# A change to a kernel

A Trainium2 kernel in raw Bass. Each change is traced through the code before it is run; then its result is given, and at the end why.

## The inputs

From the reference program:

~~~python
D_MODEL = 1024
BATCH = 1
SEQ = 256
DEPTH = 2
HEAD_DIM = 64
MLA_HEADS = D_MODEL // 2 // HEAD_DIM
MLA_NOPE = 64
MLA_ROPE = 32
MLA_QK = MLA_NOPE + MLA_ROPE
MLA_V = HEAD_DIM
Q_LORA = 3 * D_MODEL // 8
KV_LORA = D_MODEL // 4
ROPE_THETA = 10000.0
Q_BLOCK = 128
DIL_HEADS = D_MODEL // 2 // HEAD_DIM
DIL_HD = HEAD_DIM
DIL_PATTERNS = ((128, 1), (512, 4), (2048, 16))
DIL_Q_BLOCK = 64
N_BUCKETS = 32
MAX_DIST = 1024
MIX_WIDTH = MLA_HEADS * MLA_V + DIL_HEADS * DIL_HD
IN_SPLITS = (Q_LORA, KV_LORA, MLA_ROPE, DIL_HEADS * DIL_HD, DIL_HEADS * DIL_HD, DIL_HEADS * DIL_HD)
IN_WIDTH = sum(IN_SPLITS)
D_FF = 2816
CONV_W = 3
EPS = 1e-6
GRID_W = 64
CTX_LEN = 256
ATTN_W = D_MODEL // 2
N_Q_HEADS = ATTN_W // HEAD_DIM
N_KV_HEADS = max(1, N_Q_HEADS // 4)
GQA_GROUP = N_Q_HEADS // N_KV_HEADS
KV_W = N_KV_HEADS * HEAD_DIM
ROPE_AXIS_DIM = HEAD_DIM // 2
FOURIER_W = D_MODEL // 4
FOURIER_GROUPS = 4
FOURIER_GROUP_DIM = FOURIER_W // FOURIER_GROUPS
HYENA_BANDS = 16
def setup_inputs(seed=0):
    out = dict(first_inputs(seed))
    for name, value in second_inputs(seed + 1).items():
        if name != "x":
            out[name + "_2"] = value
    return out
def setup_inputs(seed=0):
    import zlib
    import numpy as np
    out = dict(_drawn_inputs(seed))
    spreads = {}
    factors = {'attn_norm': 7.655,
     'g_cq': 8.0,
     'g_ckv': 8.0,
     'g_mla_q': 8.0,
     'g_mla_k': 8.0,
     'g_dil_q': 8.0,
     'g_dil_k': 8.0,
     'conv_b': 5.238,
     'g_pre_mix_2': 3.54,
     'g_post_mix_2': 16.594,
     'g_post_ffn_2': 20.339,
     'g_q_2': 8.0,
     'g_k_2': 8.0,
     'b_hy_conv_2': 30.431,
     'hy_b1_2': 6.263,
     'hy_fr1_2': 8.0,
     'hy_b2_2': 4.174,
     'hy_fr2_2': 8.0,
     'b_ffn_conv_2': 7.129,
     'g_pre_ffn_2': 3.62}
    for name, (base, spread) in spreads.items():
        noise = np.random.default_rng([zlib.crc32(name.encode()), seed]).standard_normal(out[name].shape)
        drawn = base * np.exp(spread * noise) if base else spread * noise
        out[name] = jnp.asarray(drawn.astype(out[name].dtype))
    for name, factor in factors.items():
        out[name] = (out[name] * factor).astype(out[name].dtype)
    return out
~~~

## The kernel

This version passes the check below. Parts that the changes do not touch are left out, as marked.

~~~python
from contextlib import ExitStack
import numpy as np
import concourse.bass as bass
from concourse import mybir
F32 = mybir.dt.float32
I32 = mybir.dt.int32
FR = mybir.dt.float32r
ALU = mybir.AluOpType
ACT = mybir.ActivationFunctionType
AX_X = mybir.AxisListType.X
P = 128
SEQ, D, L = 256, 1024, 2
KD = D // P
NT = SEQ // P
HEADS, HD, MQK, ROPE = 8, 64, 96, 32
# ... lines 16 to 28 left out
SLOTS = 4
CH = 2048
TOEP = 384
PIECES = 3
# ... lines 33 to 39 left out
COL = {}
_at = 0
for _n, _r in COLS:
    COL[_n] = _at
    _at += _r
NCOLS = _at
NGRP = (NCOLS + P - 1) // P
def constants():
# ... lines 48 to 77 left out
    hot = np.zeros((33, 512))
    hot[buck, np.arange(512)] = 1.0
    cnt = (n <= 64) * 1 + ((n % 4 == 0) & (n <= 256)) * 1 + ((n % 16 == 0) & (n <= 1024)) * 1
    hot[32] = np.where(cnt > 0, np.log(np.maximum(cnt, 1)), -1e30)
# ... lines 82 to 89 left out
def build(nc, A, out, known):
# ... lines 91 to 93 left out
    def sem(name):
        return ctx.enter_context(nc.semaphore(name))
    with ctx:
        ring = sb("ring", [P, SLOTS, CH])
        xs = sb("xs", [P, 4, D])
# ... lines 99 to 102 left out
        colp = sb("colp", [P, NGRP * P])
        ident = sb("ident", [P, P])
# ... lines 105 to 115 left out
        eps_col = sb("eps_col", [P, 4])
        root = sb("root", [P, 16])
# ... lines 118 to 121 left out
        csil = sb("csil", [P, 8, 32])
# ... lines 123 to 146 left out
        stage = w_at(8192, NGRP, P)
        toep = w_at(0, HEADS, TOEP)
        rcs = w_at(3072, 2, NT, 16)
# ... lines 150 to 185 left out
        V_full = sem("V_full")
        V_free = sem("V_free")
# ... lines 188 to 192 left out
        cond_silu = sem("cond_silu")
# ... lines 194 to 207 left out
        ident_in = sem("ident_in")
# ... lines 209 to 211 left out
        ones_written = sem("ones_written")
# ... lines 213 to 220 left out
        rows_in = sem("rows_in")
        rows_normalised = sem("rows_normalised")
        silu_done = sem("silu_done")
        sine_arg = sem("sine_arg")
        sine_done = sem("sine_done")
        sum_of_squares = sem("sum_of_squares")
        table_in = sem("table_in")
# ... lines 228 to 234 stand in the diff
               "exp_done": exp_done, "ffn_act": ffn_act, "filter_abs": filter_abs, "filter_ready":
               filter_ready, "gain1_in": gain1_in, "gate_cols": gate_cols, "gate_stored": gate_stored, "gate_in": gate_in, "gqa_heads": gqa_heads,
               "head_squares": head_squares, "hyena_out": hyena_out, "hyena_prod": hyena_prod,
               "hyena_u": hyena_u, "ident_in": ident_in, "latent_norm": latent_norm, "mla_heads":
               mla_heads, "modulation_ready": modulation_ready, "ones_written": ones_written,
               "out_stored": out_stored, "head_sums": head_sums, "probs_ready": probs_ready, "residual_updated":
# ... lines 241 to 248 stand in the diff
        used = sem("chunk_used")
        count = {}
        marks = {}
        def mark(cat, *key, by=1):
            count[cat] = count.get(cat, 0) + by
            marks[(cat,) + key] = count[cat]
            if cat in ("V_free", "S_free"):
                marks[(cat,) + key] = marks[("n", cat[0]) + key] + 1
            return by
        def at(cat, *key):
            return known.get((cat,) + key, 1)
        def bank(kind, *key):
            n = known.get(("n", kind) + key, 0)
            return (PSV if kind == "V" else PSS)[:, n % 4, :]
        gate_dram = nc.dram_tensor("gate_scratch", [L, 32, P], F32, kind="Internal").ap()
        tab_dram = nc.dram_tensor("bias_scratch", [HEADS, 512], F32, kind="Internal").ap()
# ... lines 265 to 273 left out
        def col(name, k, rows=P):
            c = COL[name] + k
            return colp[0:rows, c:c + 1]
# ... lines 277 to 281 left out
        first_piece = {}
# ... lines 283 to 381 left out
        relb = ones33[0:33, 0:HEADS]
        hot = w_at(13568, 512)[0:33, :]
        tabrow = w_at(17792, 512)[0:HEADS, :]
        invf = w_at(14080, 16)
        sarg = view(S2, 0, 2, NT, 16)
# ... lines 387 to 410 left out
        def units_block1():
            u = []
            for h in range(8):
                r = slice(64 * (h % 2), 64 * (h % 2) + 64)
                u.append(dict(scores=[(dT[r, h // 2, t * P:(t + 1) * P], dT[r, 4 + h // 2, :], slice(t * SEQ, (t + 1) * SEQ))
                                      for t in range(NT)],
                              bias=[toep[:, h, P:P + SEQ], toep[:, h, 0:SEQ]], nseg=2, half=True,
                              pv=[(dvh[:, k, h, :], t, k, k) for t in range(NT) for k in range(NT)],
                              dst=(4 + h // 2, slice(SEQ, 512))))
            for h in range(8):
                u.append(dict(scores=[(qkT[0:MQK, h, t * P:(t + 1) * P], qkT[0:MQK, 8 + h, :], slice(t * SEQ, (t + 1) * SEQ))
                                      for t in range(NT)], bias=None, nseg=2, half=False,
                              pv=[(vh[:, k, h, :], t, k, k) for t in range(NT) for k in range(NT)],
                              dst=(h // 2, slice(SEQ, 512))))
            return u
        def units_block2(l):
            u = []
            for t in range(NT):
                for j in range(4):
                    for g in range(2):
                        r = slice(64 * g, 64 * g + 64)
                        u.append(dict(scores=[(bqT[r, j, t * P:(t + 1) * P], bqT[r, 4, :], slice(0, 512))],
                                      bias=None, nseg=1, half=True,
                                      pv=[(bv[:, k, g, :], 0, k, k) for k in range(4)],
                                      dst=(j, slice(t * P, (t + 1) * P))))
            if l == 0:
                for j in range(4):
                    for g in range(2):
                        r = slice(64 * g, 64 * g + 64)
                        u.append(dict(scores=[(bqT[r, j, SEQ + t * P:SEQ + (t + 1) * P], bqT[r, 4, SEQ:512], slice(t * SEQ, (t + 1) * SEQ))
                                              for t in range(NT)], bias=None, nseg=2, half=True,
                                      pv=[(bv[:, 2 + k, g, :], t, k, k) for t in range(NT) for k in range(NT)],
                                      dst=(j, slice(SEQ, 512))))
# ... lines 444 to 450 stand in the diff
                n *= d
            return n
        block = ctx.enter_context(nc.Block())
        @block.tensor
        def _(pe):
# ... lines 456 to 459 left out
            def open_(kind, *key):
                n = nth[kind]
                nth[kind] += 1
                marks[("n", kind) + key] = n
                if n >= 4:
                    pe.wait_ge(FREE[kind], n - 3)
                return (PSV if kind == "V" else PSS)[:, n % 4, :]
            def mm(o, a, b, start=True, stop=True):
                return pe.matmul(o, a, b, start=start, stop=stop, skip_group_check=True)
            def chunk():
# ... lines 470 to 473 left out
                pe.wait_ge(loaded[i % SLOTS], 32 * (i // SLOTS + 1))
# ... lines 475 to 483 left out
            def mm3(o, a, b, start, stop):
                settle(mm(o, a[0], b[0], start, False))
                mm(o, a[0], b[1], False, False)
                return mm(o, a[1], b[0], False, stop)
            def keep_clock(kind, n, width=256):
                b = (PSV if kind == "V" else PSS)[:, nth[kind] % 4, :]
                if n and nth[kind] >= 4:
                    pe.wait_ge(FREE[kind], nth[kind] - 3)
                for _ in range(n):
                    settle(mm(b[:, 0:width], ident[:, :], colp[:, 0:width] if width > P else ident[:, :]))
# ... lines 494 to 501 left out
            def transposes(kind, key, pairs, rows=P):
                b = open_(kind, *key)
                for k, (src, cols) in enumerate(pairs):
                    ins = pe.transpose(b[0:src.shape[-1], cols], src, ident[0:rows, 0:rows])
                    if k < len(pairs) - 1:
                        settle(ins)
                ins.then_inc(FULL[kind], mark(kind + "_full", *key))
# ... lines 509 to 523 left out
            def have_features(ph, tiles, spare=0):
                keep_clock("V", spare)
                pe.wait_ge(feat_split, at("feat_split", ph, tiles[-1]))
# ... lines 527 to 604 left out
            def modulation_step(l, cs, i):
                if i == 0:
                    pe.wait_ge(cond_silu, at("cond_silu", "all"))
# ... lines 608 to 630 left out
            def hyena_filter(l, part):
                ph = ("filter", l)
                hw1, hw2, hw3 = hws[l]
                if part == 0:
                    pe.wait_ge(block2_in, at("block2_in", "all"))
                    mm(open_("V", ph, "h1")[0:64, 0:SEQ], hw1, zt).then_inc(V_full, mark("V_full", ph, "h1"))
                if part == 1:
                    pe.wait_ge(sine_done, at("sine_done", ph, 1))
                    mm(open_("V", ph, "h2")[0:64, 0:SEQ], hw2, h1[0:64, :]).then_inc(V_full, mark("V_full", ph, "h2"))
                if part == 2:
                    pe.wait_ge(sine_done, at("sine_done", ph, 2))
                    for t in range(NT):
                        mm(open_("V", ph, "h3", t), h2[0:64, t * P:(t + 1) * P], hw3).then_inc(V_full, mark("V_full", ph, "h3", t))
                if part == 3:
                    pe.wait_ge(filter_abs, at("filter_abs", ph))
                    accum(open_("V", ph, "hnorm")[:, 0:HYW],
                          [(ones[:, :], habs[:, t, c * HYW:(c + 1) * HYW]) for t in range(NT) for c in range(2)], "V", (ph, "hnorm"))
                if part == 4:
                    pe.wait_ge(filter_ready, at("filter_ready", ph))
                    for f in range(2):
                        b = open_("V", ph, "KF", f)
# ... lines 652 to 654 left out
            def ffn(ph, ntok, tiles, act):
                for j in range(NJ):
                    if ph == ("b1", L - 1) and j in FILTER_AT:
                        hyena_filter(*FILTER_AT[j])
                    for g in range(2):
                        tile_split(ntok, ph, "up", j, g)
                banks = [(t, h, "VS"[t % 2], open_("VS"[t % 2], ph, "down", t, h)) for t in tiles for h in range(2)]
                for (t, h, kind, b), j, w in piece_order(banks, NJ, True):
                    if (t, h) == (0, 0):
                        pe.wait_ge(act_split, at("act_split", ph, j))
                    c, n = slice(t * P, (t + 1) * P), slice(h * 512, (h + 1) * 512)
                    ins = mm3(b[:, :], (hH[:, j % KD, c], hL[:, j % KD, c]), (w[0][:, 0, n], w[1][:, 0, n]), j == 0, j == NJ - 1)
# ... lines 667 to 688 stand in the diff
                        transposes("VS"[t], (ph, "lat", base, t),
                                   [(lat[:, t, off + k * P:off + (k + 1) * P], slice(k * P, k * P + P)) for k in range(kin)])
# ... lines 691 to 702 left out
                if l == 0:
                    pe.wait_ge(table_spread, at("table_spread", "all"))
                    for h in range(HEADS):
                        src = bands[0][:, h, :] if h < 5 else bands[5][:, h - 5, :]
                        ins = mm(open_("VS"[h % 2], "band", h)[:, 0:TOEP], flip, src)
# ... lines 708 to 710 left out
                for t in range(NT):
                    for g in range(2):
                        transposes("VS"[g], (ph, "dT", t, g),
                                   [(dqk[:, t, 8 * g + 2 * k:8 * g + 2 * k + 2, :].rearrange("p a b -> p (a b)"),
                                     slice(k * P, k * P + P)) for k in range(4)])
                def mla_transposes(t):
                    pe.wait_ge(mla_heads, at("mla_heads", ph))
                    for g in range(4):
                        transposes("VS"[g % 2], (ph, "qkT", t, g), [(qk[:, t, 4 * g + k, :], slice(k * P, k * P + P)) for k in range(4)])
# ... lines 720 to 726 left out
                have_features(ph + ("ffn",), range(NT), 4)
                ffn(ph, SEQ, range(NT), act1)
            for l in range(L):
# ... lines 730 to 759 left out
                for s in range(nt // 2):
                    keep_clock("V", 5 if s == 0 else 0)
                    pe.wait_ge(hyena_u, at("hyena_u", ph, s))
                    transposes("V", (ph, "uT", s), [(hy[:, 4 + c, s * SEQ + t * P:s * SEQ + (t + 1) * P],
                                                    slice((2 * t + c) * P, (2 * t + c + 1) * P)) for t in range(NT) for c in range(2)])
                    keep_clock("V", 1)
                    pe.wait_ge(V_free, at("V_free", ph, "uT", s))
                    for f in range(2):
                        b = open_("V", ph, "U", s, f)
# ... lines 769 to 772 left out
                    keep_clock("V", 2)
                    pe.wait_ge(hyena_prod, at("hyena_prod", ph, s))
                    b = open_("V", ph, "y", s)
# ... lines 776 to 780 left out
                keep_clock("V", 5 if last else 0)
                pe.wait_ge(gqa_heads, at("gqa_heads", ph))
                for t in range(4):
                    if t < nt:
                        transposes("V", (ph, "bqT", t), [(bqk[:, t, 2 * k:2 * k + 2, :].rearrange("p a b -> p (a b)"),
                                                          slice(k * P, k * P + P)) for k in range(4)])
                    transposes("S", (ph, "bkT", t), [(bqk[:, t, 8:10, :].rearrange("p a b -> p (a b)"), slice(0, P))])
# ... lines 788 to 793 left out
                    project_split(range(nt), [512] * nt, (ph, "out", c), tail=c == 1)
                to_features(ph + ("ffn",), range(nt), 1, MOD2[l]["ffn"], (9, 0) if last else (9, 0, 0, 3))
# ... lines 796 to 805 stand in the diff
                r = 0
                while r < rows:
# ... lines 808 to 824 stand in the diff
                        sp.wait_ge(used, n)
                    else:
                        sp.wait_ge(piece_split, n)
                v = slot_view(i)
                for (ks, cs, *rows), src in parts:
                    sp.dma_start(v[rows[0] if rows else slice(0, P), ks, cs], src).then_inc(loaded[i % SLOTS], 16)
        def ffn_products(gp, ph, ntok, act):
            def product(j):
                gp.wait_ge(silu_done, at("silu_done", ph, j))
                if j == 0 and ph[0] == "b1":
                    gp.wait_ge(V_free, at("V_free", ph, "out", 1, 1))
                if j == 0 and ph[0] == "b2":
                    gp.wait_ge(residual_updated, at("residual_updated", ph, "mix", ntok // P - 1))
                gp.wait_ge(V_free, at("V_free", ph, "up", j, 1))
                gp.tensor_tensor(act[:, j, 0:ntok], cbuf(2 * j)[:, 0:ntok], cbuf(2 * j + 1)[:, 0:ntok], ALU.mult).then_inc(ffn_act, mark("ffn_act", ph, j))
            def split(j):
# ... lines 841 to 843 left out
                if j >= KD:
                    gp.wait_ge(piece_used, first_piece[ph, "down"] + j - KD + 1)
# ... lines 846 to 856 left out
        def _(gp):
            def load(o, i, cat, *key):
                gp.dma_start(o, i).then_inc(SEM[cat], mark(cat, *key, by=16))
            gp.memset(ones[:, :], 1.0).then_inc(ones_written, mark("ones_written", "all"))
            gp.memset(ones33[:, :], 1.0).then_inc(ones_written, mark("ones_written", "all"))
            for i, n in enumerate((1, HD, MQK)):
                gp.memset(eps_col[:, i:i + 1], n * EPS).then_inc(ones_written, mark("ones_written", "all"))
            gp.memset(csil[:, :, :], 0.0).then_inc(ones_written, mark("ones_written", "all"))
            gp.memset(gmc[:, :, :], 1.0).then_inc(ones_written, mark("ones_written", "all"))
            gp.memset(stage[:, NGRP - 1, :], 0.0).then_inc(ones_written, mark("ones_written", "all"))
            gp.wait_ge(ones_written, at("ones_written", "all"))
# ... lines 868 to 874 left out
            for l in range(L):
                if l:
                    gp.wait_ge(mla_heads, at("mla_heads", ("b1", l - 1)))
# ... lines 878 to 883 left out
                if l == 0:
                    gp.wait_ge(V_free, at("V_free", "table"))
                    load(tab_dram, tabrow, "table_out", "all")
                    gp.wait_ge(table_out, at("table_out", "all"))
                    for h0, h1_ in ((0, 5), (5, 8)):
                        load(bands[h0], bass.AP(tab_dram.tensor, 512 * h0, [[1, P], [512, h1_ - h0], [1, TOEP]]),
                             "table_spread", "all")
                if l == L - 1:
                    gp.wait_ge(V_free, at("V_free", ("b1", l), "out", 1, 1))
                    for f in range(L):
                        for o, i in ((hws[f][0], A["hy_w1_2"][f]), (hws[f][1], A["hy_w2_2"][f]), (hws[f][2], A["hy_w3_2"][f])):
                            load(o, i, "block2_in", "all")
                    load(zt, A["k_zt"], "block2_in", "all")
                    for o, i in ((decay, "k_decay"), (dftF, "k_dftf"), (dftI, "k_dfti"), (foul, "k_foul"), (foud, "k_foud")):
                        load(o, A[i].rearrange("t p n -> p t n"), "block2_in", "all")
                    for t in range(NT):
                        load(xs[:, 2 + t, :], A["ctx_2"][0, t * P:(t + 1) * P, :], "block2_in", "all")
                    for f in range(L):
                        for j, nm in enumerate(("g_q_2", "g_k_2")):
                            load(gq2[:, f, j, :], A[nm][f:f + 1, :].to_broadcast([P, HD]), "block2_in", "all")
                ffn_products(gp, ("b1", l), SEQ, act1)
            for l in range(L):
                ph = ("b2", l)
                sides = 1 if l == L - 1 else 2
# ... lines 908 to 910 left out
                for w, stage_ in enumerate(("mix", "ffn")):
                    if w:
                        gp.wait_ge(residual_updated, at("residual_updated", ph, "mix", 2 * sides - 1))
# ... lines 914 to 916 left out
                ffn_products(gp, ph, SEQ if l == L - 1 else 512, act2)
            gp.wait_ge(residual_updated, at("residual_updated", ("b2", L - 1), "ffn", 1))
            for t in range(NT):
                load(out[0, t * P:(t + 1) * P, :], xs[:, t, :], "out_stored", "all")
            gp.wait_ge(out_stored, at("out_stored", "all"))
# ... lines 922 to 928 stand in the diff
                return 1
            def told(cat, *key):
                by = mark(cat, *key)
                newest[0], newest[1] = SEM[cat], marks[(cat,) + key]
                return by
            def wrap(x, k, r):
# ... lines 935 to 938 left out
                src = x
                for c in (C1, C2, C3):
                    v.scalar_tensor_tensor(r, k, -c, src, ALU.mult, ALU.add).then_inc(vector_step, step())
                    v.wait_ge(vector_step, steps[0])
                    src = r
# ... lines 944 to 957 left out
            def splits_to(q, ahead=PIECES - 1):
                q = same_section(q, min(q + ahead, len(pieces) - 1))
                while split_n[0] <= q:
                    p = split_n[0]
                    split_n[0] += 1
                    raw, hi, lo = piece_views(p)
                    v.wait_ge(piece_high, p + 1)
                    v.tensor_tensor(lo, raw, hi.bitcast(F32), ALU.subtract).then_inc(piece_split, told("piece_split", p))
            def split_out(dst, src, cat, *key):
                k, c = dst
                v.tensor_copy(hH[:, k, c], src).then_inc(vector_step, step())
                v.wait_ge(vector_step, steps[0])
                return v.tensor_tensor(hL[:, k, c], src, hH[:, k, c].bitcast(F32), ALU.subtract).then_inc(SEM[cat], told(cat, *key))
            def to_features(ph, tiles, gain, shift=None, mod=(0, ()), before=None):
                tiles = list(tiles)
                for i in range(len(tiles) + 2):
                    if i < len(tiles):
# ... lines 975 to 977 left out
                        v.wait_ge(root_ready, at("root_ready", ph, t))
# ... lines 979 to 986 stand in the diff
                        t = tiles[i - 1]
# ... lines 988 to 991 left out
                        for k in range(4):
                            o, src = raw_h[:, t % 2, k, :], b[:, k * P:(k + 1) * P]
                            if shift:
                                ins = v.tensor_scalar(o, src, gain(k, t), shift(k, t), ALU.mult, ALU.add)
                            else:
                                ins = v.tensor_scalar(o, src, gain(k, t), None, ALU.mult)
                        ins.then_inc(V_free, told("V_free", ph, "hT", t))
                    if i >= 2:
                        t = tiles[i - 2]
                        c = slice(t * P, (t + 1) * P)
# ... lines 1002 to 1005 left out
            def add_down(ph):
                def add(t):
                    if t >= NT:
                        return
                    for h in range(2):
                        v.wait_ge(FULL["VS"[t]], at("VS"[t] + "_full", ph, "down", t, h))
                        b = bank("VS"[t], ph, "down", t, h)
                        x = xs[:, t, h * 512:(h + 1) * 512]
                        v.tensor_tensor(x, x, b[:, :], ALU.add).then_inc(FREE["VS"[t]], told("VS"[t] + "_free", ph, "down", t, h))
                return add
            def attention(ph, units, l=0, mods={}, heads=None):
                n = len(units) // 2
                for p in range(n + 2):
                    if heads and p in (2, 3):
                        heads(p - 2)
                    for i in (2 * p, 2 * p + 1) if p < n else ():
# ... lines 1022 to 1033 left out
                        else:
                            v.wait_ge(S_full, at("S_full", ph, "score", i))
                            src = bank("S", ph, "score", i)
                            v.tensor_reduce(mx[:, m:m + g], src.rearrange("p (g k) -> p g k", g=g), AX_X, ALU.max, negate=True).then_inc(row_max, told("row_max", ph, i))
# ... lines 1038 to 1080 left out
                v.tensor_copy(mrow[:, :], bank("V", "modrow", l, c)).then_inc(V_free, told("V_free", "modrow", l, c))
            def modulation_col(l, c):
                v.wait_ge(V_full, at("V_full", "modcol", l, c))
                m = COL["b_mod_2"] + 48 * l + 4 * c
                v.tensor_tensor(modc[:, l, :, 4 * c:4 * c + 4], bank("V", "modcol", l, c)[:, 0:8].rearrange("p (m v) -> p v m", v=2),
                                colp[:, m:m + 4].unsqueeze(1).to_broadcast([P, 2, 4]), ALU.add).then_inc(V_free, told("V_free", "modcol", l, c))
            def hyena_filter(l, part):
                ph = ("filter", l)
                if part < 2:
# ... lines 1090 to 1092 left out
                    v.tensor_scalar(ha[0:64, :], bank("V", ph, h)[0:64, 0:SEQ], col(bn, l, 64), col(fn, l, 64),
                                    ALU.add, ALU.mult).then_inc(V_free, told("V_free", ph, h))
                    v.wait_ge(V_free, at("V_free", ph, h))
                    wrap(ha[0:64, :], hk[0:64, :], ha[0:64, :]).then_inc(sine_arg, told("sine_arg", ph, part + 1))
# ... lines 1097 to 1100 left out
                        v.tensor_tensor(hfil[:, t, :], bank("V", ph, "h3", t), decay[:, t, :], ALU.mult).then_inc(V_free, told("V_free", ph, "h3", t))
# ... lines 1102 to 1115 left out
                        v.tensor_copy(KFL[l][:, f_, :, :], bank("V", ph, "KF", f_).rearrange("p (r c) -> p r c", r=2)).then_inc(V_free, told("V_free", ph, "KF", f_))
            def ffn_taps(ph, ntok, wname, l):
                for j in range(NJ):
                    if ph == ("b1", L - 1) and j in FILTER_AT:
                        hyena_filter(*FILTER_AT[j])
                    b, k = [], []
                    for g in range(2):
                        splits_to(first_piece[ph, "up"] + 2 * j + g)
# ... lines 1124 to 1132 left out
                        taps(b[g], cbuf(2 * j + g)[:, 0:ntok], ntok, None, col(wname, l * 132 + 88 + u), False).then_inc(V_free, told("V_free", ph, "up", j, g))
# ... lines 1134 to 1139 left out
                v.tensor_tensor(x1, tmp[0], tmp[1], ALU.subtract).then_inc(vector_step, step())
                return v.tensor_tensor(x2, tmp[2], tmp[3], ALU.add)
# ... lines 1142 to 1149 stand in the diff
                v.wait_ge(rope_in, at("rope_in", "all"))
                v.tensor_copy(posf[:, :], posi[:, :]).then_inc(vector_step, step())
                v.wait_ge(vector_step, steps[0])
                for t in range(NT):
                    v.tensor_scalar(sar2[:, 0, t, :], invf, posf[:, t:t + 1], None, ALU.mult).then_inc(vector_step, step())
                v.wait_ge(vector_step, steps[0])
                f = "p a b -> p (a b)"
                wrap(sar2[:, 0, :, :].rearrange(f), sar3[:, 0, :, :].rearrange(f), sarg[:, 1, :, :].rearrange(f)).then_inc(vector_step, step())
                v.wait_ge(vector_step, steps[0])
                v.tensor_scalar(sarg[:, 0, :, :], sarg[:, 1, :, :], 0.5, None, ALU.mult).then_inc(sine_arg, told("sine_arg", "rope"))
                v.wait_ge(sine_done, at("sine_done", "rope"))
                v.tensor_tensor(rcs[:, 0, :, :], rcs[:, 0, :, :], rcs[:, 0, :, :], ALU.mult).then_inc(vector_step, step())
                v.wait_ge(vector_step, steps[0])
# ... lines 1163 to 1175 stand in the diff
                    b = bank("V", ph, "in", i, 0)
                    v.tensor_copy(o, b[:, :].rearrange("p (h d) -> p h d", h=8)).then_inc(V_free, told("V_free", ph, "in", i, 0))
                splits_to(first_piece[ph, "in", 0] + 3)
# ... lines 1179 to 1184 stand in the diff
                v.tensor_copy(lat[:, 0, QL:QL + KVL], b[:, 0:KVL])
                v.tensor_copy(qk[:, 0, 8:16, 64:96], b[:, KVL:KVL + ROPE].unsqueeze(1).to_broadcast([P, 8, ROPE])).then_inc(V_free, told("V_free", ph, "in", 1, 0))
                splits_to(first_piece[ph, "in", 2])
                v.wait_ge(root_ready, at("root_ready", ph, "lat", 3, 1))
                inverse(rr[:, 8:12], ss[:, 8:12], root[:, 8:12])
# ... lines 1190 to 1205 left out
                splits_to(first_piece[ph, "in", 4], 1)
# ... lines 1207 to 1210 left out
                v.wait_ge(sine_done, at("sine_done", "rope"))
                v.wait_ge(gain1_in, at("gain1_in", l))
                for i, f, o in ((0, 0, 0), (1, 1, 16), (2, 0, 16), (3, 1, 0)):
                    v.tensor_tensor(rtab[:, i, :, :, :], rcs[:, f, :, :].unsqueeze(2).to_broadcast([P, NT, 2, 16]),
# ... lines 1215 to 1218 left out
                if l == 0:
                    for h in range(0, HEADS, 2):
                        v.wait_ge(V_full, at("V_full", "band", h))
                        v.tensor_copy(toep[:, h, :], bank("V", "band", h)[:, 0:TOEP]).then_inc(V_free, told("V_free", "band", h))
# ... lines 1223 to 1255 left out
                        v.tensor_tensor(x, x, b[:, :], ALU.add).then_inc(V_free, told("V_free", ph, "out", c, t))
# ... lines 1257 to 1259 left out
                    v.tensor_tensor(x, x, bank("V", ph, "out", 1, t), ALU.add).then_inc(V_free, told("V_free", ph, "out", 1, t))
# ... lines 1261 to 1264 left out
            for l in range(L):
# ... lines 1266 to 1282 left out
                def post(stage_, tiles):
                    for t in tiles:
# ... lines 1285 to 1289 left out
                        v.tensor_tensor(xs[:, t, :], xs[:, t, :], mixo[:, t, :], ALU.add).then_inc(residual_updated, told("residual_updated", ph, stage_, t))
# ... lines 1291 to 1299 left out
                v.tensor_copy(grow[:, :], bank("V", ph, "gates")[0:32, 0:P]).then_inc(V_free, told("V_free", ph, "gates"))
# ... lines 1301 to 1358 left out
                    v.tensor_copy(uT.rearrange("p t c -> p (t c)"), b[:, :]).then_inc(V_free, told("V_free", ph, "uT", s))
# ... lines 1360 to 1388 left out
                    v.tensor_copy(bqT[:, 0:4, t * P:(t + 1) * P], b[:, :].rearrange("p (k n) -> p k n", k=4)).then_inc(V_free, told("V_free", ph, "bqT", t))
# ... lines 1390 to 1396 left out
                            v.tensor_copy(mixo[:, t, c * 512:(c + 1) * 512], b[:, :]).then_inc(V_free, told("V_free", ph, "out", c, t))
                        if c == 1:
                            post("mix", [t])
                v.wait_ge(residual_updated, at("residual_updated", ph, "mix", nt - 1))
# ... lines 1401 to 1408 left out
                        v.tensor_copy(mixo[:, t, h * 512:(h + 1) * 512], b[:, :]).then_inc(V_free, told("V_free", ph, "down", t, h))
# ... lines 1410 to 1413 left out
        def _(ac):
# ... lines 1415 to 1421 left out
            def splits_to(q, ahead=PIECES - 1):
                q = same_section(q, min(q + ahead, len(pieces) - 1))
                while split_n[0] <= q:
                    p = split_n[0]
                    split_n[0] += 1
                    raw, hi, lo = piece_views(p)
                    i = pieces[p][0]
                    if pieces[p - 1][0] != i or p == 0:
                        ac.wait_ge(loaded[i % SLOTS], 32 * (i // SLOTS + 1))
                    if p >= PIECES:
                        ac.wait_ge(piece_used, p - PIECES + 1)
                    copy(hi, raw).then_inc(piece_high, mark("piece_high", p))
            squared = []
            def sumsq(x, n, c, *key):
# ... lines 1436 to 1441 left out
                ac.activation(ss[:, c:c + 1], ss[:, c:c + 1], ACT.Identity, scale=1.0 / n, bias=eps_col[:, 0:1]).then_inc(root_ready, mark("root_ready", *key))
# ... lines 1443 to 1462 left out
            def attention(ph, units, heads=None):
                n = len(units) // 2
                for p in range(n + 1):
                    if heads and p in (2, 3):
                        heads(p - 2)
                    for i in (2 * p, 2 * p + 1) if p < n else ():
# ... lines 1469 to 1472 left out
                        if u["bias"] is not None:
                            ac.wait_ge(V_free, at("V_free", ph, "score", i))
                            src = probs(i)
                        else:
                            ac.wait_ge(row_max, at("row_max", ph, i))
                            ac.wait_ge(S_full, at("S_full", ph, "score", i))
                            src = bank("S", ph, "score", i)
                        for t in range(g):
                            ins = ac.activation(probs(i)[:, t * w:(t + 1) * w], src[:, t * w:(t + 1) * w], ACT.Exp,
# ... lines 1482 to 1491 left out
            def ffn_centre(ph, ntok, wname, bname, l):
                for j in range(NJ + 1):
                    if ph == ("b1", L - 1) and j - 1 in FILTER_AT:
                        f, part = FILTER_AT[j - 1]
                        if part < 2:
                            ac.wait_ge(sine_arg, at("sine_arg", ("filter", f), part + 1))
                            ac.activation((h1, h2)[part][0:64, :], ha[0:64, :], ACT.Sin).then_inc(sine_done, mark("sine_done", ("filter", f), part + 1))
# ... lines 1499 to 1501 left out
                    if j < NJ:
                        for g in range(2):
                            splits_to(first_piece[ph, "up"] + 2 * j + g)
# ... lines 1505 to 1511 left out
                    if j >= 1:
# ... lines 1513 to 1533 stand in the diff
                    b = bank("S", ph, "in", i, 1)
                    copy(o, b[:, :].rearrange("p (h d) -> p h d", h=8)).then_inc(S_free, mark("S_free", ph, "in", i, 1))
                splits_to(first_piece[ph, "in", 0] + 3)
# ... lines 1537 to 1542 stand in the diff
                copy(lat[:, 1, QL:QL + KVL], b[:, 0:KVL])
                copy(qk[:, 1, 8:16, 64:96], b[:, KVL:KVL + ROPE].unsqueeze(1).to_broadcast([P, 8, ROPE])).then_inc(S_free, mark("S_free", ph, "in", 1, 1))
# ... lines 1545 to 1559 left out
                splits_to(first_piece[ph, "in", 4], 1)
# ... lines 1561 to 1578 left out
                if l == 0:
                    for h in range(1, HEADS, 2):
# ... lines 1581 to 1604 left out
            for l in range(L):
# ... lines 1606 to 1610 left out
                for t in range(4):
                    if l:
                        ac.wait_ge(residual_updated, at("residual_updated", ("b2", l - 1), "ffn", t))
                    elif t < 2:
                        ac.wait_ge(FREE["VS"[t]], at("VS"[t] + "_free", ("b1", L - 1), "down", t, 1))
# ... lines 1616 to 1680 left out
                for t in range(nt):
                    ac.wait_ge(residual_updated, at("residual_updated", ph, "mix", t))
# ... lines 1683 to 1693 left out
def kernel(**inputs):
# ... lines 1695 to 1700 left out
    for _ in range(2):
        nc = _bacc.Bacc("TRN2", target_bir_lowering=False, num_devices=1)
        A = {n[3:]: nc.dram_tensor(n, a.shape, mybir.dt.from_np(a.dtype), kind="ExternalInput").ap() for n, a in arrays.items()}
# ... lines 1704 to 1707 left out
~~~

## The check

Each version is built for the chip and then run in the instruction-level simulator with its race detector on. The run must end, and the outputs must be finite and agree with the reference within bounds. A version can fail by a data race, a semaphore race, a deadlock, NaN or inf, wrong values, a read of memory that it has not written, or a refusal by the build. The simulator fills memory that was never written with NaN and refuses most reads of bytes that still belong to an earlier tile. The race detector takes semaphore waits and drains, with what follows from them, as order. Queue order serves between TensorE's matmuls and transposes, except in the row-tile case below; on another engine it does not order a compute instruction's write after an earlier compute instruction's read, whatever the distance. It also counts as data races, when nothing orders them, two engines on one PSUM bank and 32-partition quadrant, reads included; two matmuls from different row tiles of one tiling mode into one bank and quadrant; and two Pool instructions in which different Q7 cores both read or both write the same 16 partitions, the cores being counted from each operand's start partition. A wait on an engine's compute instruction covers its earlier compute instructions. Most reads of SBUF or PSUM bytes last written under another tensor's name are refused, padding included.

## Change 1, to the kernel above

~~~diff
--- before.py
+++ after.py
@@ -228,7 +228,8 @@
         table_out = sem("table_out")
         table_spread = sem("table_spread")
         vector_step = sem("vector_step")
-        x_in = sem("x_in")
+        x_in = [sem("x_in0"), sem("x_in1")]
+        first_rows_in = sem("first_rows_in")
         SEM = {"act_split": act_split, "feat_high": feat_high, "feat_split": feat_split, "piece_high": piece_high,
                "piece_split": piece_split, "V_full": V_full, "V_free": V_free, "S_full": S_full, "S_free": S_free, "block2_in":
                block2_in, "centre_tap": centre_tap, "cond_silu": cond_silu, "dil_heads": dil_heads,
@@ -241,8 +242,7 @@
                residual_updated, "rope_in": rope_in, "row_max": row_max, "rows_in": rows_in,
                "rows_normalised": rows_normalised, "silu_done": silu_done, "sine_arg": sine_arg,
                "sine_done": sine_done, "sum_of_squares": sum_of_squares, "table_in": table_in,
-               "table_out": table_out, "table_spread": table_spread, "vector_step": vector_step, "x_in":
-               x_in}
+               "table_out": table_out, "table_spread": table_spread, "vector_step": vector_step}
         FULL = {"V": V_full, "S": S_full}
         FREE = {"V": V_free, "S": S_free}
         loaded = [sem(f"loaded{i}") for i in range(SLOTS)]
@@ -444,7 +444,7 @@
             return u
         units1 = units_block1()
         units2 = [units_block2(l) for l in range(L)]
-        FILTER_AT = {2 * (5 * l + p) + 1: (l, p) for l in range(L) for p in range(5)}
+        FILTER_AT = {2 * (5 * l + p) + 3: (l, p) for l in range(L) for p in range(5)}
         def size(ap):
             n = 1
             for d in ap.shape[1:]:
@@ -667,22 +667,22 @@
                     if j == NJ - 1:
                         ins.then_inc(FULL[kind], mark(kind + "_full", ph, "down", t, h))
             pe.wait_ge(ident_in, at("ident_in", "all"))
-            keep_clock("V", 20, P)
-            pe.wait_ge(rows_in, at("rows_in", "all"))
-            for g in range(0, NGRP, 4):
-                transposes("V", ("cols", g), [(stage[:, g + k, :], slice(k * P, k * P + P)) for k in range(min(4, NGRP - g))])
+            keep_clock("V", 12, P)
+            pe.wait_ge(first_rows_in, at("first_rows_in", "all"))
+            transposes("V", ("first_cols",), [(stage[0:16, 0, :], slice(0, 16))], 16)
             for l in range(L):
                 ph = ("b1", l)
                 to_features(ph + ("mix",), range(NT), 0, MOD1[l]["start"])
-                if l == 0:
-                    pe.wait_ge(table_in, at("table_in", "all"))
-                    pe.wait_ge(ones_written, at("ones_written", "all"))
-                    ins = mm(open_("V", "table")[0:HEADS, 0:512], relb, hot)
-                    ins.then_inc(V_full, mark("V_full", "table"))
-                pe.wait_ge(V_free, at("V_free", "cols", 4))
                 have_features(ph + ("mix",), range(NT), (6, 4)[l])
                 for i, n in enumerate((QL, KVL + ROPE, 512)):
                     project_split(range(NT), [n] * NT, (ph, "in", i))
+                    if l == 0 and i == 0:
+                        pe.wait_ge(rows_in, at("rows_in", "all"))
+                        for g in range(0, NGRP, 4):
+                            transposes("V", ("cols", g), [(stage[:, g + k, :], slice(k * P, k * P + P)) for k in range(min(4, NGRP - g))])
+                        pe.wait_ge(table_in, at("table_in", "all"))
+                        ins = mm(open_("V", "table")[0:HEADS, 0:512], relb, hot)
+                        ins.then_inc(V_full, mark("V_full", "table"))
                 for kin, base, off in ((3, 0, 0), (2, 3, QL)):
                     for t in range(NT):
                         pe.wait_ge(latent_norm, at("latent_norm", ph, base, t))
@@ -796,10 +796,14 @@
                 have_features(ph + ("ffn",), range(nt), 2)
                 ffn(ph, ntok, range(nt), act2)
                 modulation(1, MOD2[l]["end"])
-        def parameter_rows(eng, half):
+        def first_rows(eng):
+            src = A["attn_norm"].rearrange("a b -> (a b)").rearrange("(r n) -> r n", n=P)
+            eng.dma_start(stage[0:16, 0, :], src).then_inc(first_rows_in, mark("first_rows_in", "all", by=16))
+        def parameter_rows(eng):
             eng.wait_ge(ones_written, at("ones_written", "all"))
-            n = 0
             for name, rows in COLS:
+                if name == "attn_norm":
+                    continue
                 dims = " ".join("abc"[:len(A[name].shape)])
                 w = 64 if name in HALF else P
                 src = A[name].rearrange(f"{dims} -> ({dims})").rearrange("(r n) -> r n", n=w)
@@ -808,17 +812,15 @@
                     g, p0 = divmod(COL[name] + r, P)
                     k = min(rows - r, P - p0)
                     for c in range(0, P, w):
-                        n += 1
-                        if n % 2 == half:
-                            eng.dma_start(stage[p0:p0 + k, g, c:c + w], src[r:r + k, :]).then_inc(rows_in, mark("rows_in", "all", by=16))
+                        eng.dma_start(stage[p0:p0 + k, g, c:c + w], src[r:r + k, :]).then_inc(rows_in, mark("rows_in", "all", by=16))
                     r += k
         @block.sync
         def _(sp):
-            sp.dma_start(xs[:, 0, :], A["x"][0, 0:P, :]).then_inc(x_in, mark("x_in", "all", by=16))
-            sp.dma_start(xs[:, 1, :], A["x"][0, P:SEQ, :]).then_inc(x_in, mark("x_in", "all", by=16))
-            sp.dma_start(ident[:, :], A["k_ident"]).then_inc(ident_in, mark("ident_in", "all", by=16))
-            parameter_rows(sp, 0)
+            for t in range(NT):
+                sp.dma_start(xs[:, t, :], A["x"][0, t * P:(t + 1) * P, :]).then_inc(x_in[t], mark("x_in", t, by=16) and 16)
             for i, (kin, n, parts) in enumerate(chunks):
+                if i == SLOTS:
+                    parameter_rows(sp)
                 if i >= SLOTS:
                     who, n = freed[i - SLOTS]
                     if who == "pe":
@@ -922,7 +924,7 @@
         @block.vector
         def _(v):
             steps = [0]
-            newest = [x_in, at("x_in", "all")]
+            newest = [ident_in, at("ident_in", "all")]
             def step():
                 steps[0] += 1
                 mark("vector_step", steps[0])
@@ -979,8 +981,11 @@
                         inverse(rr[:, t:t + 1], ss[:, t:t + 1], root[:, t:t + 1])
                         v.tensor_scalar(xn[:, t % 2, :], xs[:, t, :], rr[:, t:t + 1], None, ALU.mult).then_inc(rows_normalised, told("rows_normalised", ph, t))
                     if i == 1 and ph == ("b1", 0, "mix"):
-                        columns()
-                        v.wait_ge(V_free, at("V_free", "cols", 4))
+                        v.wait_ge(V_full, at("V_full", "first_cols"))
+                        v.tensor_copy(colp[:, 0:16], bank("V", "first_cols")[:, 0:16]).then_inc(V_free, told("V_free", "first_cols"))
+                        v.wait_ge(V_free, at("V_free", "first_cols"))
+                    if i == 2 and ph == ("b1", 0, "mix"):
+                        splits_to(0, 0)
                     if i >= 1:
                         modulation_step(*mod, i - 1)
                     if 1 <= i <= len(tiles):
@@ -1142,8 +1147,9 @@
             def columns(*_):
                 for g in range(0, NGRP, 4):
                     n = min(4, NGRP - g) * P
+                    k = 0 if g else 16
                     v.wait_ge(V_full, at("V_full", "cols", g))
-                    v.tensor_copy(colp[:, g * P:g * P + n], bank("V", "cols", g)[:, 0:n]).then_inc(V_free, told("V_free", "cols", g))
+                    v.tensor_copy(colp[:, g * P + k:g * P + n], bank("V", "cols", g)[:, k:n]).then_inc(V_free, told("V_free", "cols", g))
             def table_and_angles():
                 v.wait_ge(V_full, at("V_full", "table"))
                 v.tensor_copy(tabrow, bank("V", "table")[0:HEADS, :]).then_inc(V_free, told("V_free", "table"))
@@ -1163,13 +1169,10 @@
                 v.tensor_scalar(rcs[:, 0, :, :], rcs[:, 0, :, :], -2.0, 1.0, ALU.mult, ALU.add).then_inc(vector_step, step())
             v.wait_ge(ident_in, at("ident_in", "all"))
             v.tensor_reduce(fold[:, :], ident[:, :].rearrange("p (j v) -> p v j", j=4)[:, 0:2, :], AX_X, ALU.add).then_inc(cond_pads, mark("cond_pads", "fold"))
-            v.wait_ge(x_in, at("x_in", "all"))
             for l in range(L):
                 ph = ("b1", l)
                 to_features(ph + ("mix",), range(NT), lambda k, t: col("attn_norm", l * 8 + k), mod=(0, MOD1[l]["start"]),
                             before=add_down(("b1", l - 1)) if l else None)
-                if l == 0:
-                    table_and_angles()
                 def input_rows(i, o):
                     splits_to(first_piece[ph, "in", i] + 3)
                     v.wait_ge(V_full, at("V_full", ph, "in", i, 0))
@@ -1179,6 +1182,11 @@
                 v.wait_ge(V_full, at("V_full", ph, "in", 0, 0))
                 b = bank("V", ph, "in", 0, 0)
                 v.tensor_copy(lat[:, 0, 0:QL], b[:, 0:QL]).then_inc(V_free, told("V_free", ph, "in", 0, 0))
+                if l == 0:
+                    splits_to(first_piece[ph, "in", 1], 0)
+                    columns()
+                    splits_to(first_piece[ph, "in", 1] + 1, 0)
+                    table_and_angles()
                 splits_to(first_piece[ph, "in", 1] + 3)
                 v.wait_ge(V_full, at("V_full", ph, "in", 1, 0))
                 b = bank("V", ph, "in", 1, 0)
@@ -1513,21 +1521,22 @@
                         ac.wait_ge(V_free, at("V_free", ph, "up", j - 1, 1))
                         o = cbuf(2 * (j - 1))[:, 0:ntok]
                         ac.activation(o, o, ACT.Silu).then_inc(silu_done, mark("silu_done", ph, j - 1))
-            parameter_rows(ac, 1)
-            ac.wait_ge(x_in, at("x_in", "all"))
+            ac.dma_start(ident[:, :], A["k_ident"]).then_inc(ident_in, mark("ident_in", "all", by=16))
+            first_rows(ac)
+            ac.wait_ge(ones_written, at("ones_written", "all"))
+            ac.activation(root[:, 0:1], eps_col[:, 0:1], ACT.Sqrt)
             for l in range(L):
                 ph = ("b1", l)
                 for t in range(NT):
                     if l:
                         ac.wait_ge(FREE["VS"[t]], at("VS"[t] + "_free", ("b1", l - 1), "down", t, 1))
+                    else:
+                        ac.wait_ge(x_in[t], 16)
                     sumsq(xs[:, t, :], D, t, ph + ("mix",), t)
                 if l == 0:
-                    ac.wait_ge(V_free, at("V_free", "cols", 4))
-                    ac.activation(csil[:, :, 0:2].rearrange("p k c -> p c k"), colp[:, COL["c_2"]:COL["c_2"] + 16].rearrange("p (c k) -> p c k", c=2), ACT.Silu).then_inc(cond_silu, mark("cond_silu", "all"))
+                    splits_to(first_piece[ph, "in", 0], 0)
+                    ac.wait_ge(V_free, at("V_free", "first_cols"))
                 to_features(ph + ("mix",), range(NT), lambda k, t: col("attn_norm", l * 8 + k))
-                if l == 0:
-                    ac.wait_ge(sine_arg, at("sine_arg", "rope"))
-                    ac.activation(rcs[:, :, :, :].rearrange("p a b c -> p (a b c)"), sarg.rearrange("p a b c -> p (a b c)"), ACT.Sin).then_inc(sine_done, mark("sine_done", "rope"))
                 def input_rows(i, o):
                     splits_to(first_piece[ph, "in", i] + 3)
                     ac.wait_ge(S_full, at("S_full", ph, "in", i, 1))
@@ -1537,6 +1546,12 @@
                 ac.wait_ge(S_full, at("S_full", ph, "in", 0, 1))
                 b = bank("S", ph, "in", 0, 1)
                 copy(lat[:, 1, 0:QL], b[:, 0:QL]).then_inc(S_free, mark("S_free", ph, "in", 0, 1))
+                if l == 0:
+                    splits_to(first_piece[ph, "in", 1] + 1, 0)
+                    ac.wait_ge(V_free, at("V_free", "cols", 4))
+                    ac.activation(csil[:, :, 0:2].rearrange("p k c -> p c k"), colp[:, COL["c_2"]:COL["c_2"] + 16].rearrange("p (c k) -> p c k", c=2), ACT.Silu).then_inc(cond_silu, mark("cond_silu", "all"))
+                    ac.wait_ge(sine_arg, at("sine_arg", "rope"))
+                    ac.activation(rcs[:, :, :, :].rearrange("p a b c -> p (a b c)"), sarg.rearrange("p a b c -> p (a b c)"), ACT.Sin).then_inc(sine_done, mark("sine_done", "rope"))
                 splits_to(first_piece[ph, "in", 1] + 3)
                 ac.wait_ge(S_full, at("S_full", ph, "in", 1, 1))
                 b = bank("S", ph, "in", 1, 1)
~~~

### Trace

1. The hunks, in order.
- `x_in` becomes two semaphores and `first_rows_in` is new. `x_in` leaves `SEM`.
- `FILTER_AT` shifts from `+1` to `+3`.
- The PE prologue transposes only `stage[0:16, 0, :]` under `("first_cols",)`. The `cols` transposes and the `table` matmul move after projection 0 of `l == 0`. The waits on `V_free cols 4` and on `ones_written` go.
- `parameter_rows` loses its half and skips `attn_norm`. `first_rows` loads 16 rows.
- SP loads `xs` per tile and issues the parameter rows at `i == SLOTS`. ACT loads `ident` and the first rows.
- `newest` starts from `ident_in`.
- Vector `to_features` copies `colp[:, 0:16]` at `i == 1` and calls `splits_to(0, 0)` at `i == 2`. `columns()` skips 16 columns of group 0.
- Vector runs `columns()` and `table_and_angles()` after the first `lat` copy.
- ACT gains a warm `Sqrt` into `root[:, 0:1]`. Its `csil` and rope `Sin` work moves after `lat[:, 1, 0:QL]`.

2. Is `x_in` still met and unambiguous? Tile t has its own semaphore, with one increment of 16, and ACT runs `ac.wait_ge(x_in[t], 16)` before `sumsq`. Vector reads `xs[:, t, :]` only after `root_ready` for that t, an increment ACT makes after that wait. The Trainium skill's DMA page says that the full 16 means all data landed, and one semaphore per transfer fits its warning. `mark(...) and 16` evaluates to 16. Closed.

3. Does `FILTER_AT` stay in range? The keys run from 3 to `2*(5+4)+3 = 21`. `NJ` is `D_FF/128 = 22`, so j goes to 21. ACT tests `j - 1` over `range(NJ + 1)`, which reaches 21 too. All ten parts are issued.

4. Is the first transpose legal and fed? The source is [16, 128], the output is `b[0:128, 0:16]` and the identity is `ident[0:16, 0:16]`. PE waits `ident_in`, then `first_rows_in`, one DMA of 16. The flattened `attn_norm` has 2*1024 values, which make 16 rows of 128. The stage memset touches group `NGRP - 1`, while the DMA touches group 0. `cols` at group 4 exists, so `NGRP` is at least 5 and the two are disjoint. That `COL["attn_norm"]` is 0 rests on left-out lines, but the slices 0:16 and 16: are consistent with it.

5. Can the later parameter loads block projection 0? SP has issued chunks 0 to 3 before `parameter_rows(sp)`. Its one wait is on `ones_written`, fed by Pool memsets that come before any visible Pool wait. Projection 0 needs 8*384 = 3072 columns of weights, which is 2 chunks of at most 2048, so PE reaches `rows_in` without anything that SP holds back. No cycle is visible here.

6. Does the table matmul still see its operands? `relb` is a view of `ones33`, which Pool memsets before its own `ones_written` wait; the loads are in left-out lines. PE keeps `table_in`, whose increments would follow that wait if the loads stand there. The removed PE wait was then covered. The issuing lines are not printed, so no fault is claimed.

7. Who reads `colp` before `columns()` now? Vector feature work for `l == 0` uses `col("attn_norm", k)` with k from 0 to 3, inside 0:16, after `v.wait_ge(V_free, at("V_free", "first_cols"))`. ACT waits for the same mark before its own `to_features`. `csil` reads `COL["c_2"]` after `V_free cols 4`. These are ordered.

8. PE reads it too. `have_features(ph + ("mix",), range(NT), (6, 4)[l])` runs `keep_clock("V", spare)` first, with spare = 6 at l = 0 and the default `width=256`. That call issues `mm(b[:, 0:width], ident[:, :], colp[:, 0:width] if width > P else ident[:, :])`. Since 256 > 128, the moving operand is `colp[:, 0:256]`. The prologue call passes P and reads `ident` instead. Do columns 16 to 255 have a writer by then?

9. In the old order PE had `pe.wait_ge(V_free, at("V_free", "cols", 4))` directly before `have_features`, so all of `colp` was filled. That wait is deleted. In the new order columns 16:256 are written only by `columns()`, which waits `V_full` of `("cols", 0)`. PE issues those transposes after `project_split` of i = 0, later than the six keep-clock matmuls in PE's own program. By the Trainium skill's TensorE page matmuls start and complete in program order. The read therefore precedes the write on every schedule. The `first_cols` copy supplies 0:16 only. No printed line writes the remaining 240 columns earlier; Pool lines 868 to 874 are left out and show no such write.

10. Does the keep-clock call wait for anything? With only `first_cols` and two `hT` openings, `nth["V"]` is 3, below 4, so `FREE` is not waited on. A larger count through left-out modulation steps would at most add a wait for an older bank, and could not make `columns()` run. The `feat_split` wait comes after the matmuls.

11. Is the 0:16 part ordered? Vector releases `rows_normalised` for tile 1 at i = 1 before it copies `first_cols`. PE's visible path to keep-clock shows no wait on `V_free first_cols`, so this may be a RAW race on those 16 columns. It depends on left-out lines 494 to 508 and `MOD1`. The write-after-read on 16:256 is ordered: vector's wait on the `cols` transpose covers PE's earlier reads.

12. Do the keep-clock results matter? The bank is overwritten by a later start matmul, so the NaN products need not reach the output. The read itself is still of unwritten bytes, which the check refuses.

13. Remaining places. The warm `Sqrt` reads `eps_col` after `ones_written`, and ACT itself rewrites `root` later. The vector copy of 16:512 and the `csil` read are ordered by `V_free`. Whether `MOD1[0]["start"]` holds steps that would wait for the now later `cond_silu` is left out. The aliasing of `stage` and `sarg` with live work buffers is also left out. Neither is guessed at.

14. Weighing: the certain fault is the six matmuls that read `colp[:, 16:256]` before any write, following the deleted wait. NaN on the way is the same event seen through its value. The possible race on `colp[:, 0:16]` comes next. The forecast is a read of never-written memory at the first `have_features`.

Verdict before the run: it reads memory that it has not written, or goes out of bounds (chance of passing: 6 in 100).

### Result

The version failed with a data race.

~~~text
RaceCondition: Single-core race (core 0)
WRITE(colp) without proper synchronization with prior op READ(colp) which is PE instruction #30, but this WRITE is only synchronized with PE instructions through #13.
Prior Instruction I-85 :  PE Matmult out=[dt.float32@psv_set+1536:[[2048, 128], [1, 256]]] in=[dt.float32@colp_set:[[1024, 128], [1, 256]], dt.float32@ident_set:[[128, 128], [1, 128]]] start_tensor_calc=True stop_tensor_calc=True tile_size=(128, 128) tile_position=(0, 0) 
Current Instruction I-11717 : DVE TensorCopy wait:S[V_full]>=1 out=[dt.float32@colp_set:[[1024, 128], [1, 16]]] in=[dt.float32@psv_set:[[2048, 128], [1, 16]]]  update:S[V_free]++1
~~~

## Trying a fix

Steps 8, 9 and 11 found it: PE #30, the first of six `have_features` clock matmuls, reads `colp[:, 0:256]` in bank 3. The copy into `colp[:, 0:16]` is ordered only through #13, the `first_cols` transpose. Those matmuls need an operand already written: `ident`, already awaited.

~~~diff
--- before.py
+++ after.py
@@ -674,5 +674,7 @@
                 ph = ("b1", l)
                 to_features(ph + ("mix",), range(NT), 0, MOD1[l]["start"])
-                have_features(ph + ("mix",), range(NT), (6, 4)[l])
+                if l == 0:
+                    keep_clock("V", 12, P)
+                have_features(ph + ("mix",), range(NT), (0, 4)[l])
                 for i, n in enumerate((QL, KVL + ROPE, 512)):
                     project_split(range(NT), [n] * NT, (ph, "in", i))
~~~

Twelve matmuls of 128 columns replace six of 256 and read only `ident`, loaded before PE starts; with a count of 0, `have_features` issues no clock matmul at `l == 0`. Later clock calls at printed places come after `latent_norm` waits, likely behind the `columns()` copies. No bank is opened, so counts stay. Likely remaining risk: aliasing in left-out views, where the parameter rows, table and angles now run later beside projection data. Chance of passing: 68 in 100.

The patched version passed the check.

The run confirms that reading `ident` removes the reported race; the patched version was not run on a chip. The patch cures the fault and gives up only the 256-column width at `l == 0`. The forecast's "loaded before PE starts" is false: PE itself waits on `ident_in` before its first matmul. That #30 is the first of the six rests on the left-out `to_features`. Bank 3 is where #30 writes its output, not where it reads `colp`. No other printed place needs mending.

## Why change 1 failed

The check sets the rule: between two engines, a write needs order from waits or drains after an earlier read of the same bytes, and a read needs it after an earlier write. Before the change, `pe.wait_ge(V_free, at("V_free", "cols", 4))` stood directly before `have_features` and put the `colp` copies first.

On a chip the order is equally open, but likely harmless: the read alters nothing in `colp`, and by the Trainium skill's PSUM page a `first_mm` matmul overwrites the elements it writes, so the product is likely discarded when bank 3 is next opened; that matmul is in left-out lines. Not run.

The trace in hindsight. Step 8 found the right instruction and step 9 the deleted wait, but step 11 left the reported pair at "may be a RAW race". The message gives the other order: the read first, then the write of 16 columns. Step 14 put the unwritten columns 16 to 255 above it as the first failure, and step 12 assumed that the check would refuse that read. Those columns have no earlier printed writer, yet the run reported the race; the message does not say why no refusal came before it.

The printed lines could have ranked the race higher, though PE's `to_features` is left out and so they do not settle it alone. (Step 11 cites left-out lines 494 to 508, but 502 to 508, `transposes`, are printed; the left-out ranges are 494 to 501 and 509 to 523.) Vector increments `rows_normalised` before `v.tensor_copy(colp[:, 0:16], ...)`, and the spare matmuls precede `pe.wait_ge(feat_split, ...)`. Nothing printed on PE's path before them waits for the `first_cols` release.

To carry over. When a wait is deleted or a table's load is moved later, list every reader of the table, warm-up matmuls with default arguments included. Test each reader against each write in both directions, before ranking an unwritten read above a race on the same instruction.
